# Transformer block: gated feed-forward layers, recurrent mixing and cross-attention

A Trainium2 kernel in Tile, and a series of changes to it. Each change is traced through the code, then its result is given.

The kernel runs a first gated feed-forward layer, a recurrent mixing stage, cross-attention and a second gated feed-forward layer over 256 tokens of width 2048. Weights stream in planned order through `weights`, one piece beyond the one in use: sync-queue DMAs load them, and ScalarE with VectorE or an accumulating DMA splits each piece into a float32r high part and a low remainder, so that TensorE adds three products per term in PSUM. Up-projection pieces are plain, mixed or fast; the last two use differences (`less`) or sums of operand blocks in place of plain blocks. Most operands live in 22 buffers of `slots`, accumulators in 8 PSUM banks, and pools opened by `scope` serve one phase each. Tile derives all waits from tile accesses, while `head`, `rest` and `late_sums` tie side work to numbered weight steps.

## The inputs

The reference program's inputs, by name, type and shape:

~~~text
x: float32 [1, 256, 2048]
mem: float32 [1, 256, 2048]
ffn1_norm: float32 [1, 2048]
ffn1_w_up: float32 [1, 2048, 11264]
ffn1_w_down: float32 [1, 5632, 2048]
mix_norm: float32 [1, 2048]
w_in: float32 [1, 2048, 10240]
b_gate: float32 [1, 2, 2048]
hgrn_lb_logits: float32 [2, 1024]
hgrn_norm: float32 [1, 1024]
conv_w: float32 [1, 4, 1024]
conv_b: float32 [1, 1024]
lru_wa: float32 [1, 8, 128, 128]
lru_ba: float32 [1, 1024]
lru_wx: float32 [1, 8, 128, 128]
lru_bx: float32 [1, 1024]
lru_lambda: float32 [1, 1024]
w_branch_a: float32 [1, 1024, 2048]
w_branch_b: float32 [1, 1024, 2048]
w_out: float32 [1, 2048, 2048]
xattn_norm: float32 [1, 2048]
mem_norm: float32 [1, 2048]
xattn_wq: float32 [1, 2048, 2048]
xattn_wkv: float32 [1, 2048, 4096]
xattn_wo: float32 [1, 2048, 2048]
ffn2_norm: float32 [1, 2048]
ffn2_w_up: float32 [1, 2048, 11264]
ffn2_w_down: float32 [1, 5632, 2048]
final_norm: float32 [2048]
~~~

## The kernel

This version passes the check below. Parts that the changes do not touch are left out, as marked.

~~~python
from contextlib import ExitStack, contextmanager
from itertools import count
import concourse.bass as bass
import concourse.tile as tile
from concourse import mybir
from concourse._compat import with_exitstack
F32 = mybir.dt.float32
F32R = mybir.dt.float32r
ACT = mybir.ActivationFunctionType
ALU = mybir.AluOpType
P = 128
T = 256
D = 2048
KT = D // P
DFF = 5632
FT = DFF // P
NG = DFF // 512
EPS = 1e-6
HEADS = 4
HD = D // HEADS
LEVELS = [1, 2, 4, 8, 16, 32, 64]
BACC = {"dynamic_dma_scratch_size": 1024}
VEC = {}
_at = 0
for _name, _n in [
    ("ffn1_norm", 16), ("mix_norm", 16), ("xattn_norm", 16), ("mem_norm", 16),
    ("ffn2_norm", 16), ("hgrn_norm", 8), ("lb0", 8), ("lb1", 8), ("lam", 8), ("conv_w", 32),
    ("conv_b", 8), ("ba", 8), ("bx", 8),
    ("ident", P), ("masks", 32 + 16 * 5),
]:
    VEC[_name] = (_at, _n)
    _at += _n
NVEC = _at
PAD = 16
def ffn_order(every=False):
    out = [(("mixed" if p > 5 else "fast") if every else "plain", 0, p) for p in range(8)]
    down = [("down", 0, 1, c, 0) for c in range(4)]
    for g in range(1, NG):
        if every:
            out += [("fast", g, p) for p in (1, 3, 4, 0, 2, 5, 6, 7)]
        elif g < 3:
            out += [(("mixed", "fast")[p % 2], g, p) for p in (0, 1, 2, 3, 5, 4, 7, 6)]
        else:
            out += [("mixed" if p == 0 or g == 3 and p == 6 else "fast", g, p)
                    for p in ((1, 3, 0, 4, 2, 6, 5, 7) if g == 3 else (1, 3, 4, 0, 2, 5, 6, 7))]
        if g > 2 and g % 2:
            down = [("down", g - 2, 2, c, b) for c in range(4) for b in (g - 2, g - 1)]
        n = 2 if g < 3 else 4
        out, down = out + down[:n], down[n:]
    return out + [("down", NG - 2, 2, c, b) for c in range(4) for b in (NG - 2, NG - 1)]
def adds(name, e):
    return name == "ffn1" and e[0] == "fast" and e[1] > 3 and e[2] in (3, 4, 5, 6)
def sums_ready(name, e):
    made = () if e[1] < 3 else (0, 5, 7) if e[1] % 2 else (0, 3, 5, 7)
    return name == "ffn2" and e[0] == "fast" and e[2] not in made
@with_exitstack
def block_kernel(ctx: ExitStack, tc: tile.TileContext, xT, xin, memT, vec, gfin, bgate, lruw, wu1, wd1, win, wv,
                 wg, wab, wout, wq, wk, wvm, wo, wu2, wd2, out_):
    nc = tc.nc
    pe, dve, act, sp = nc.tensor, nc.vector, nc.scalar, nc.sync
    def pool(name, bufs, **kw):
        return ctx.enter_context(tc.tile_pool(name=name, bufs=bufs, **kw))
# ... lines 63 to 66 left out
    slots = pool("slots", 22)
    small = pool("small", 2)
    psum = pool("psum", 8, space=bass.MemoryType.PSUM)
    kept = pool("kept", 1, space=bass.MemoryType.DRAM)
    scoped = {}
    @contextmanager
    def scope(**pools):
        with ExitStack() as inner:
            for name, bufs in pools.items():
                scoped[name] = inner.enter_context(tc.tile_pool(name=name, bufs=bufs, reuse_waits="tile"))
            yield
            for name in pools:
                del scoped[name]
    def slot(dt=F32, name="slot"):
        return slots.tile([P, 1024], dt, name=name, tag="slot")
    def t1(name="t1"):
        return scoped["tmp"].tile([P, T], F32, name=name, tag="t1")
    def bank(name="acc"):
        return psum.tile([P, 512], F32, name=name, tag="acc")
    vt = const.tile([P, NVEC], F32, name="vt")
    small_n = VEC["ident"][0]
    act.dma_start(vt[:, :small_n], vec[:, :small_n])
    def col(name, i=0, n=1):
        a = VEC[name][0] + i
        return vt[:, a:a + n]
    ones = const.tile([P, P], F32, name="ones")
    dve.memset(ones, 1.0)
    warm = bank("warm")
    for _ in range(16):
        pe.matmul(warm[:, :P], ones, ones, start=True, stop=True)
    eps = const.tile([P, 1], F32, name="eps")
    act.activation(eps, ones[:, :1], ACT.Copy, scale=EPS)
    xt = [const.tile([P, 4 * T], F32, name=f"x{q}") for q in range(4)]
    x = [xt[k // 4][:, (k % 4) * T:(k % 4 + 1) * T] for k in range(KT)]
    ident = col("ident", 0, P)
    done = {}
    def split(h, l, raw):
        done["high"] = act.activation(h, raw, ACT.Copy).ins
        done["low"] = dve.tensor_tensor(out=l, in0=raw, in1=h.bitcast(F32), op=ALU.subtract).ins
    def split_tiles():
        return hp.tile([P, 2048], F32R, name="h", tag="h"), lp.tile([P, 2048], F32R, name="l", tag="l")
    plan, ahead, made_ahead = [], [], []
    orders = {"ffn1": ffn_order(), "ffn2": ffn_order(every=True)}
    def plan_ffn(name, wu, wd):
        for e in orders[name]:
            src = wd[e[4], e[3]] if e[0] == "down" else wu[e[1], e[2]]
            kind = "fast" if e[0] == "fast" else "added" if e[:2] == ("mixed", 3) else "plain"
            if e[0] == "down" and 0 < e[4] < NG - 1 and e[4] % 2 == 0 and e[3] % 2:
                kind = "added"
            if adds(name, e):
                kind = "fast added"
            if sums_ready(name, e):
                kind = "ready"
                t = kept.tile([P, 2048], F32, name=f"t{e[1]}_{e[2]}")
                made_ahead.append((src, t))
                src = src, t
            plan.append(((name,) + e, src, kind))
    def plan_columns(name, w, which):
        plan.extend(((name, i), w[i], "plain") for i in which)
    def plan_rows(name, w, g):
        plan.extend(((name, g, kq), w[g, kq], "plain") for kq in range(w.shape[1]))
    plan_ffn("ffn1", wu1, wd1)
    first_middle = len(plan)
    for hf in range(2):
# ... lines 131 to 146 left out
    plan_ffn("ffn2", wu2, wd2)
    head, rest = [], {}
    def make_ahead(src, to):
        t = scoped["prep"].tile([P, 2048], F32, name="prep", tag="prep")
        nc.gpsimd.dma_start(t, src)
        yield
        b = [t[:, i * 512:(i + 1) * 512] for i in range(4)]
        with tc.issue_after(done["low"]):
            for o, x, y in ((1, 0, 1), (0, 0, 2), (2, 2, 1), (3, 3, 2)):
                dve.tensor_tensor(out=b[o], in0=b[x], in1=b[y], op=ALU.subtract)
        nc.gpsimd.dma_start(to, t)
        yield
    under_way = []
    def beside(i):
        if under_way and (i >= under_way[0][0] or "prep" not in scoped):
            next(under_way.pop(0)[1])
        if made_ahead and "prep" in scoped and i >= turn[0] and i < first_second - 4:
            turn[0] = i + (3 + len(made_ahead) % 2 if "scores" in scoped else 3 if len(made_ahead) % 3 else 2)
            steps = make_ahead(*made_ahead.pop(0))
            next(steps)
            under_way.append((i + (2 if "scores" in scoped else 3), steps))
    turn = [first_middle + 2]
    planned = count()
    in_turn = ExitStack()
    def weights(*key):
        while plan and len(ahead) < 2:
            i = next(planned)
            k, src, kind = plan.pop(0)
            if i == 0:
                in_turn.enter_context(tc.manual_schedule(engines={sp.engine, act.engine, dve.engine}))
            if i < len(head):
                head[i]()
            if plan and plan[0][2] == "added":
                begun.append(begin_added(plan[0][1]))
            ahead.append((k, prepare(src, kind, 4 if i < 4 else 1)))
            if i in rest:
                rest[i]()
            beside(i)
            if i == 7:
                in_turn.close()
        k, w = ahead.pop(0)
        assert k == key, (k, key)
        return w
    begun = []
    loads = count()
    def raw_tile():
        if "raw2" in scoped and next(loads) % 5 > 2:
            return scoped["raw2"].tile([P, 2048], F32, name="raw2", tag="raw2")
        return rawp.tile([P, 2048], F32, name="raw", tag="raw")
    def begin_added(src):
        raw = raw_tile()
        l = lp.tile([P, 2048], F32R, name="l", tag="l")
        sp.dma_start(raw, src)
        act.activation(l, raw, ACT.Copy, scale=-1.0)
        nc.gpsimd.dma_start(l, src, accum_op=ALU.add)
        return raw, l
    def prepare(src, kind, cuts=1):
        if kind == "added":
            raw, l = begun.pop(0)
            h = hp.tile([P, 2048], F32R, name="h", tag="h")
            done["high"] = act.activation(h, raw, ACT.Copy).ins
            return h, l
        raw = raw_tile()
        n = 2048 // cuts
        if kind == "plain":
            h, l = split_tiles()
            for a in range(0, 2048, n):
                sp.dma_start(raw[:, a:a + n], src[:, a:a + n])
                split(h[:, a:a + n], l[:, a:a + n], raw[:, a:a + n])
            return h, l
        if kind == "ready":
            src, t = src
            sp.dma_start(raw[:, 512:], src[:, 512:])
            td = raw_tile()
            sp.dma_start(td, t)
        else:
            sp.dma_start(raw, src)
            if "raw2" in scoped:
                td = raw_tile()
            else:
                td = scoped["wide"].tile([P, 2048], F32, name="td", tag="wide")
            two = [v[:, a:a + 1024].rearrange("p (i n) -> p i n", i=2) for v, a in ((td, 0), (raw, 512))]
            dve.tensor_tensor(out=two[0], in0=raw[:, None, :512].broadcast_to([P, 2, 512]), in1=two[1],
                              op=ALU.subtract)
            dve.tensor_tensor(out=td[:, 1024:1536], in0=raw[:, 1024:1536], in1=td[:, :512], op=ALU.subtract)
            dve.tensor_tensor(out=td[:, 1536:], in0=raw[:, 1536:], in1=td[:, 1024:1536], op=ALU.subtract)
        h, l = split_tiles()
        if kind != "fast added":
            split(h[:, 512:], l[:, 512:], raw[:, 512:])
        else:
            act.activation(l[:, 512:], raw[:, 512:], ACT.Copy, scale=-1.0)
            nc.gpsimd.dma_start(l[:, 512:], src[:, 512:], accum_op=ALU.add)
            done["high"] = act.activation(h[:, 512:], raw[:, 512:], ACT.Copy).ins
        th = hp.tile([P, 2048], F32R, name="h", tag="h")
        if "wide" in scoped:
            tl = scoped["wide"].tile([P, 2048], F32R, name="tl", tag="wide")
        else:
            tl = lp.tile([P, 2048], F32R, name="tl", tag="l")
        for a in (0, 1024):
            split(th[:, a:a + 1024], tl[:, a:a + 1024], td[:, a:a + 1024])
        return (h, l), (th, tl)
    def product(xs, *ws, late=()):
        accs = [bank() for _ in ws]
        def part(acc, w, ks):
            h, l = w
            for k in ks:
                pe.matmul(acc, h[:, k * P:(k + 1) * P], xs[k], start=k == 0, stop=False)
            flush(late)
            for k in ks:
                done["product"] = pe.matmul(acc[:, :T], l[:, k * P:(k + 1) * P], xs[k][:, :T], start=False,
                                            stop=k == KT - 1).ins
        parts = [range(KT)] if len(ws) == 1 else [range(KT - 4), range(KT - 4, KT)]
        for ks in parts:
            for acc, w in zip(accs, ws):
                part(acc, w, ks)
        return accs
    def two_ahead(xs, name, i, at, late=()):
        if i == at:
            both = product(xs, weights(name, i), weights(name, i + 1), late=late)
            two_ahead.next = both[1]
            return both[0]
        return two_ahead.next if i == at + 1 else product(xs, weights(name, i))[0]
    def rows_product(accs, xs, w, k0, first, last):
        terms = [(xs[k0 + j], t, j) for j in range(4) for t in range(2)]
        h, l = ([v[:, j * 512:(j + 1) * 512] for j in range(4)] for v in w)
        for x, t, j in terms:
            pe.matmul(accs[t], x[:, t * P:][:, :P], h[j], start=first and j == 0, stop=False)
            pe.matmul(accs[t], x[:, T + t * P:][:, :P], h[j], start=False, stop=False)
        for x, t, j in terms:
            done["product"] = pe.matmul(accs[t], x[:, t * P:][:, :P], l[j], start=False, stop=last and j == 3).ins
    def flush(late):
        while late:
            late.pop(0)()
    def summed(acc, out=None, by=None):
        lo = t1("lo")
        act.activation(lo, acc[:, T:], ACT.Copy)
        out = t1("sum") if out is None else out
        dve.tensor_tensor(out=out, in0=acc[:, :T], in1=lo, op=ALU.add)
        if by is not None:
            dve.tensor_tensor(out=out, in0=out, in1=by, op=ALU.mult)
        return out
    class Operands:
        def __init__(self):
            self.tiles = []
            self.cur = None
        def new(self):
            if len(self.tiles) % 2 == 0:
                self.cur = slot(F32R, "ops")
            t = self.cur[:, (len(self.tiles) % 2) * 512:][:, :512]
            self.tiles.append(t)
            return t
        def add(self, src, gain=None):
            t = self.new()
            if gain is None:
                act.activation(t[:, :T], src, ACT.Copy)
                dve.tensor_tensor(out=t[:, T:], in0=src, in1=t[:, :T].bitcast(F32), op=ALU.subtract)
            else:
                act.activation(t[:, :T], src, ACT.Copy, scale=gain)
                dve.scalar_tensor_tensor(out=t[:, T:], in0=src, scalar=gain, in1=t[:, :T].bitcast(F32),
                                         op0=ALU.mult, op1=ALU.subtract)
            return t
        def add_two(self, acc):
            a = self.new()
            self.new()
            ov = self.cur.rearrange("p (z s c) -> p z s c", z=2, s=2)
            av = acc.rearrange("p (z c) -> p z c", z=2)
            act.activation(ov[:, :, 0], av, ACT.Copy)
            dve.tensor_tensor(out=ov[:, :, 1], in0=av, in1=ov[:, :, 0].bitcast(F32), op=ALU.subtract)
    class Squares:
        def __init__(self):
            self.ss = None
        def add(self, src):
            if self.ss is None:
                self.ss = small.tile([P, T], F32, name="ss", tag="ss", bufs=1)
                act.activation(self.ss, src, ACT.Square)
            else:
                s = t1("sq")
                act.activation(s, src, ACT.Square)
                dve.tensor_tensor(out=self.ss, in0=self.ss, in1=s, op=ALU.add)
        def rstd(self):
            acc = bank()
            pe.matmul(acc[:, :T], ones, self.ss, start=True, stop=True)
            std = t1("std")
            act.activation(std, acc[:, :T], ACT.Sqrt, bias=eps, scale=1.0 / D)
            r = small.tile([P, T], F32, name="rstd", tag="rstd", bufs=2)
            dve.reciprocal(out=r, in_=std)
            return r
        def rstd_tokens(self):
            acc = bank()
            for t in range(2):
                pe.matmul(acc[:, t:t + 1], self.ss[:, t * P:(t + 1) * P], ones[:, :1], start=True, stop=True)
            std = small.tile([P, 2], F32, name="stdt", tag="stdt")
            act.activation(std, acc[:, :2], ACT.Sqrt, bias=eps, scale=1.0 / D)
            r = small.tile([P, 2], F32, name="rtok", tag="rtok")
            dve.reciprocal(out=r, in_=std)
            return r
    FFN1_POOLS = dict(wide=3, hd=1, xd=2)
    FFN2_POOLS = dict(wide=2, raw2=2, hid=1, hd=1)
    class TokenSquares:
        def __init__(self):
            self.ss = small.tile([P, 8 + PAD], F32, name="sst", tag="sst")[:, :8]
        def add(self, c, ts=range(2)):
            for t in ts:
                name = "hd" if "hd" in scoped else "tmp2"
                junk = scoped[name].tile([P, 512], F32, name="junk", tag=name)
                act.activation(junk, xt[c][:, t * 512:(t + 1) * 512], ACT.Square,
                               accum_out=self.ss[:, t * 4 + c:t * 4 + c + 1])
        def rstd_tokens(self, ts=range(2)):
            std = small.tile([P, 2], F32, name="stdt", tag="stdt")
            r = small.tile([P, 2], F32, name="rtok", tag="rtok")
            a, n = ts[0], len(ts)
            s, q = std[:, a:a + n], r[:, a:a + n]
            dve.tensor_reduce(out=s, in_=self.ss[:, 4 * a:4 * (a + n)].rearrange("p (t c) -> p t c", t=n),
                              axis=mybir.AxisListType.X, op=ALU.add)
            act.activation(s, s, ACT.Sqrt, bias=eps, scale=1.0 / D)
            dve.reciprocal(out=q, in_=s)
            return r
    def root_ready(x):
        root = small.tile([P, 1], F32, name="root", tag="root")
        act.activation(root, x[:, :1], ACT.Abs)
        act.activation(root, root, ACT.Sqrt)
    def by_feature(r):
        diag = t1("diag")
        for t in range(2):
            dve.tensor_scalar(out=diag[:, t * P:(t + 1) * P], in0=ident, scalar1=r[:, t:t + 1], scalar2=None,
                              op0=ALU.mult)
        acc = bank()
        pe.matmul(acc[:, :T], ones, diag, start=True, stop=True)
        o = small.tile([P, T], F32, name="rstd", tag="rstd", bufs=2)
        act.activation(o, acc[:, :T], ACT.Copy)
        return o
    def turned(tile, which=range(2)):
        accs = [bank() for _ in which]
        for y, acc in zip(which, accs):
            for z in range(2):
                for t in range(2):
                    pe.transpose(acc[:, z * T + t * P:][:, :P], tile[:, t * 512 + (2 * y + z) * P:][:, :P], ident)
        return accs
    def normed(ops, c, gain):
        accs = turned(xt[c])
        for m in range(4):
            ops.add(accs[m // 2][:, m % 2 * T:][:, :T], col(gain, 4 * c + m))
    BOTH = [2, 4, 6]
    xd = []
    def operand_pairs(src, gain, q, xg, out, every=False):
        for a in src:
            i = len(out)
            g = xg[:, i * 512:(i + 1) * 512]
            for z in range(2):
                act.activation(g[:, z * T:][:, :T], a[:, z * T:(z + 1) * T], ACT.Copy,
                               scale=col(gain, 4 * q + 2 * i + z))
            h, l = slot(F32R, "xh"), slot(F32R, "xl")
            split(h[:, :512], l[:, :512], g)
            less = None if i else (h[:, 512:768], l[:, 512:768])
            if every:
                less = None
                if q == 3:
                    if not i:
                        xd.append(slot(F32R, "xd"))
                    less = [xd[-1][:, a:a + 256] for a in (512 * i, 512 * i + 256)]
            elif 2 * q + i in BOTH:
                n = 512 * (BOTH.index(2 * q + i) % 2)
                if not n:
                    xd.append(scoped["xd"].tile([P, 1024], F32R, name="xd", tag="xd"))
                less = [xd[-1][:, a:a + 256] for a in (n, n + 256)]
            out.append(((h, l), less))
        def sums(which=((0, "less"), (0, "sums"), (1, "less"), (1, "sums"))):
            s = slot(name="xs")
            for i, ((h, l), less) in enumerate(out):
                a = [xg[:, i * 512 + j * P:][:, :P] for j in range(4)]
                def made(h, l, n, at, terms):
                    o = [s[:, at + j * P:][:, :P] for j in range(n)]
                    for j, (x, y, op) in enumerate(terms(o)):
                        dve.tensor_tensor(out=o[j], in0=x, in1=y, op=op)
                    split(h, l, s[:, at:at + n * P])
                if less and (i, "less") in which:
                    made(*less, 2, 0, lambda o: ((a[0], a[1], ALU.subtract), (a[2], a[3], ALU.subtract)))
                if (every or i or 2 * q in BOTH) and (i, "sums") in which:
                    if not every and not i and len(which) > 1:
                        s = slot(name="xs")
                    made(h[:, 512:], l[:, 512:], 4, 512 * i,
                         lambda o: ((a[1], a[3], ALU.add), (o[0], a[0], ALU.subtract),
                                    (a[1], a[0], ALU.subtract), (a[2], o[1], ALU.subtract)))
        return sums
    held = []
    def three(products, last=0, hold=False):
        for acc, (ah, al), (bh, bl), start, _ in products:
            pe.matmul(acc, ah, bh, start=start, stop=False)
            pe.matmul(acc, al, bh, start=False, stop=False)
        for acc, (ah, al), (bh, bl), _, stop in held + products[last:] + ([] if hold else products[:last]):
            pe.matmul(acc, ah, bl, start=False, stop=stop)
        held[:] = products[:last] if hold else []
    def part(pair, i, n):
        return [v[:, i * n:(i + 1) * n] for v in pair]
    PRODUCTS = {
# ... lines 442 to 446 left out
    def ffn(name, pairs, sq, then, begin=(), sums=()):
# ... lines 448 to 456 left out
        def activate(sg, gate, up, t):
            act.activation(sg, gate, ACT.Silu, scale=rstd[:, t:t + 1])
            dve.scalar_tensor_tensor(out=sg, in0=up, scalar=rstd[:, t:t + 1], in1=sg, op0=ALU.mult, op1=ALU.mult)
        def turn(g, hid):
            for y in range(2):
                acc = bank()
                for z in range(2):
                    for t in range(2):
                        pe.transpose(acc[:, z * T + t * P:][:, :P], hid[t][:, (2 * y + z) * P:][:, :P], ident)
                o = slot(F32R, "hidop")
                ov = o.rearrange("p (z s c) -> p z s c", z=2, s=2)
                av = acc.rearrange("p (z c) -> p z c", z=2)
                act.activation(ov[:, :, 0], av, ACT.Copy)
                dve.tensor_tensor(out=ov[:, :, 1], in0=av, in1=ov[:, :, 0].bitcast(F32), op=ALU.subtract)
                hids[2 * g + y] = o
        def tick():
            for i in range(len(late)):
                n, f = late.pop(0)
                if n > 1:
                    late.append((n - 1, f))
                else:
                    f()
        for at, e in enumerate(order):
# ... lines 480 to 482 left out
            if kind != "down":
# ... lines 484 to 496 left out
                if ends or last:
                    if ends or kind == "plain":
                        if "hid" in scoped:
                            ev = [scoped[n].tile([P, 1024], F32, name=n, tag=n) for n in ("hid", "hd")]
                            e0, e3, e1, e2 = (v[:, i:i + 512] for v in ev for i in (0, 512))
                        else:
                            ev = scoped["wide"].tile([P, 2048], F32, name="ev", tag="wide")
# ... lines 504 to 523 left out
            else:
# ... lines 525 to 527 left out
                for t in range(2):
# ... lines 529 to 534 left out
                    if block == first + n - 1:
                        o = xt[c][:, t * 512:(t + 1) * 512]
                        done["residual"] = dve.scalar_tensor_tensor(out=o, in0=accs["down"][t], scalar=0.5, in1=o,
                                                                    op0=ALU.mult, op1=ALU.add).ins
                        if block == NG - 1:
                            then(c, t)
# ... lines 541 to 544 left out
            tick()
    pairs1, sq1 = [], TokenSquares()
    xq, sums1 = {}, []
    def head_x(p):
        q = p // 2
        if p % 2 == 0:
            xq[q] = slot(name="xf"), slot(name="xg"), []
        src, xg, out = xq[q]
        a = p % 2 * 512
        sp.dma_start(src[:, a:a + 512], xT[:, p * 512:(p + 1) * 512])
        sums = operand_pairs([src[:, a:a + 512]], "ffn1_norm", q, xg, out)
        if p % 2:
            sums1.append(sums)
        pairs1.append(out[-1])
    def head_residual(i):
        for c in (2 * i, 2 * i + 1):
            for t in range(2):
                sp.dma_start(xt[c][:, t * 512:(t + 1) * 512], xin[t * P:(t + 1) * P, c * 512:(c + 1) * 512])
            sq1.add(c)
        if i:
            sp.dma_start(vt[:, small_n:NVEC], vec[:, small_n:])
    head += [lambda p=p: head_x(p) for p in range(8)]
    for i in range(2):
        rest[4 + i] = lambda i=i: head_residual(i)
    for q, i in enumerate((3, 7, 8, 9)):
        rest[i] = lambda q=q: sums1[q](((0, "less"), (1, "sums")))
    def late_sums(q):
        with tc.issue_after(done["low"]):
            sums1[q](((0, "sums"),))
    for q, i in ((1, 16), (2, 17), (3, 26)):
        rest[i] = lambda q=q: late_sums(q)
    par = const.tile([P, 96], F32, name="par")
    lb, oml, c8, nc8 = (par[:, i * 8:(i + 1) * 8] for i in range(4))
    w = [par[:, 32 + i * 8:40 + i * 8] for i in range(8)]
    def parameters():
        l0, l1, lam = col("lb0", 0, 8), col("lb1", 0, 8), col("lam", 0, 8)
        dve.tensor_tensor(out=w[0], in0=l0, in1=l1, op=ALU.max)
        dve.tensor_tensor(out=w[1], in0=l0, in1=w[0], op=ALU.subtract)
        dve.tensor_tensor(out=w[2], in0=l1, in1=w[0], op=ALU.subtract)
        act.activation(w[1], w[1], ACT.Exp)
        act.activation(w[2], w[2], ACT.Exp)
        dve.tensor_tensor(out=w[2], in0=w[1], in1=w[2], op=ALU.add)
        dve.reciprocal(out=w[2], in_=w[2])
        dve.tensor_tensor(out=lb, in0=w[1], in1=w[2], op=ALU.mult)
        dve.tensor_scalar(out=oml, in0=lb, scalar1=-1.0, scalar2=1.0, op0=ALU.mult, op1=ALU.add)
        act.activation(w[3], lam, ACT.Abs)
        act.activation(w[3], w[3], ACT.Exp, scale=-1.0)
        dve.tensor_scalar(out=w[4], in0=w[3], scalar1=2.0, scalar2=None, op0=ALU.add)
        dve.reciprocal(out=w[4], in_=w[4])
        dve.tensor_tensor(out=w[4], in0=w[3], in1=w[4], op=ALU.mult)
        dve.tensor_tensor(out=w[5], in0=w[4], in1=w[4], op=ALU.mult)
        dve.tensor_scalar(out=w[6], in0=w[5], scalar1=1.0 / 19, scalar2=None, op0=ALU.mult)
        for k in range(8, 0, -1):
            dve.scalar_tensor_tensor(out=w[6], in0=w[6], scalar=1.0 / (2 * k + 1), in1=w[5],
                                     op0=ALU.add, op1=ALU.mult)
        dve.scalar_tensor_tensor(out=w[6], in0=w[6], scalar=1.0, in1=w[4], op0=ALU.add, op1=ALU.mult)
        dve.tensor_scalar(out=w[7], in0=lam, scalar1=0.0, scalar2=None, op0=ALU.min)
        dve.scalar_tensor_tensor(out=w[7], in0=w[6], scalar=-2.0, in1=w[7], op0=ALU.mult, op1=ALU.add)
        dve.tensor_scalar(out=c8, in0=w[7], scalar1=8.0, scalar2=None, op0=ALU.mult)
        dve.tensor_scalar(out=nc8, in0=w[7], scalar1=-8.0, scalar2=None, op0=ALU.mult)
    xs2, sq2 = Operands(), TokenSquares()
    late2 = []
    def to_mix(c, t):
# ... lines 608 to 610 left out
        if c == 0:
            with tc.issue_after(done["residual"]):
                parameters()
        if c == 2:
            root_ready(xt[c])
        if c < 3:
            normed(xs2, c, "mix_norm")
        else:
            late2.append(lambda: normed(xs2, c, "mix_norm"))
    with scope(**FFN1_POOLS):
        ffn("ffn1", pairs1, sq1, to_mix)
    middle = ExitStack()
    middle.enter_context(scope(tmp=8, tmp2=2))
    parts = middle.enter_context(ExitStack())
    parts.enter_context(scope(scores=1, extra=2, prep=1))
    xs = xs2.tiles
    side = []
    def pump(n):
        while n > 0 and side:
            try:
                with tc.issue_after(done["product"]):
                    n -= n if next(side[0]) else 1
            except StopIteration:
                side.pop(0)
    def heads(t):
        return t.rearrange("p (h t) -> p h t", h=4)
    Q, F, G, XB, GB = ({} for _ in range(5))
    v = [scoped["extra"].tile([P, 1024], F32, name=f"v{t}", tag="extra") for t in range(2)]
    rs = {}
    def proj(i):
        acc = two_ahead(xs, "in", i, 8, late2)
        if not rs:
            rs["t"] = sq2.rstd_tokens()
            rs["f"] = by_feature(rs["t"])
        return acc
    def unit_silu(to, base, i):
        hf, h = divmod(i, 4)
        if h == 0:
            to[hf] = slot(name="silu")
        s = summed(proj(base + i), by=rs["f"])
        o = heads(to[hf])[:, h]
        act.activation(o, s, ACT.Sigmoid)
        dve.tensor_tensor(out=o, in0=o, in1=s, op=ALU.mult)
    def unit_f(i):
        hf, h = divmod(i, 4)
        if h == 0:
            F[hf] = slot(name="f")
        s = summed(proj(8 + i), by=rs["f"])
        o = heads(F[hf])[:, h]
        act.activation(s, s, ACT.Sigmoid)
        dve.tensor_scalar(out=o, in0=s, scalar1=oml[:, i:i + 1], scalar2=lb[:, i:i + 1], op0=ALU.mult, op1=ALU.add)
    def unit_plain(to, base, i):
        hf, h = divmod(i, 4)
        if h == 0:
            to[hf] = slot(name="plain")
        summed(proj(base + i), out=heads(to[hf])[:, h], by=rs["f"])
    vacc = {}
    def unit_v(g, kq):
        if kq == 0:
            vacc[g] = [bank(), bank()]
        rows_product(vacc[g], xs, weights("v", g, kq), 4 * kq, kq == 0, kq == 3)
        if kq == 3:
            for t in range(2):
                act.activation(v[t][:, g * 512:(g + 1) * 512], vacc[g][t], ACT.Copy, scale=rs["t"][:, t:t + 1])
# ... lines 675 to 689 left out
    Y = {}
    S = scoped["scores"].tile([P, 3 * 512], F32, name="S", tag="S")
    dve.memset(S[:, :1024], 0.0)
    def hgrn(hf):
# ... lines 694 to 761 left out
        for pair in range(2):
# ... lines 763 to 777 left out
            std = scoped["tmp2"].tile([P, 512], F32, name="ostd", tag="part")
# ... lines 779 to 789 left out
    def room():
        while under_way:
            next(under_way.pop(0)[1])
        parts.close()
        parts.enter_context(scope(prep=3))
        return
        yield
# ... lines 797 to 856 left out
    def branch_a():
        for h in range(8):
            ys.add(heads(Y["a", h // 4])[:, h % 4])
            yield
# ... lines 861 to 868 left out
    def merge(c, accs):
        m = slot(name="merge")
        for t in range(2):
            o = m[:, t * 512:(t + 1) * 512]
            g = [gates[2 * c + b][:, t * 512:(t + 1) * 512] for b in range(2)]
            dve.tensor_tensor(out=o, in0=accs[0][t], in1=g[0], op=ALU.mult)
            dve.tensor_tensor(out=g[1], in0=accs[1][t], in1=g[1], op=ALU.mult)
            dve.tensor_tensor(out=o, in0=o, in1=g[1], op=ALU.add)
        def turn():
            for acc in turned(m):
                merged.add_two(acc)
        late.append(turn)
# ... lines 881 to 889 left out
    def to_residual(c, accs):
        for t in range(2):
            o = xt[c][:, t * 512:(t + 1) * 512]
            dve.tensor_tensor(out=o, in0=accs[t], in1=o, op=ALU.add)
    xs3, sq3 = Operands(), TokenSquares()
    for c in range(4):
        accs = [bank(), bank()]
# ... lines 897 to 900 left out
        if c == 2:
            root_ready(xt[c])
        sq3.add(c)
        late.append(lambda c=c: normed(xs3, c, "xattn_norm"))
    qs = Operands()
    ms, sqm = Operands(), Squares()
    for m in range(KT):
        acc = two_ahead(xs3.tiles, "q", m, 0, late)
        if m == 0:
            rstd = by_feature(sq3.rstd_tokens())
            dve.tensor_scalar(out=rstd, in0=rstd, scalar1=HD ** -0.5, scalar2=None, op0=ALU.mult)
        qs.add(summed(acc, by=rstd))
        for i in range(2 * m, 2 * m + 2) if m < 4 else (m + 4,) if m < 12 else ():
            if i % 4 == 0:
                mt = slot(name="mem")
                sp.dma_start(mt, memT[:, i * T:(i + 4) * T])
            mk = heads(mt)[:, i % 4]
            ms.add(mk, col("mem_norm", i))
            sqm.add(mk)
    ks = Operands()
    for m in range(KT):
        acc = two_ahead(ms.tiles, "k", m, 0)
        if m == 0:
            rmem, rmtok = sqm.rstd(), sqm.rstd_tokens()
        ks.add(summed(acc, by=rmem))
    probs = {}
    def scores(h):
        p = slot(name="p")
        pv = p.rearrange("p (t m) -> p t m", t=4)
        for t in range(2):
            acc = bank()
            for j in range(4):
                d = h * 4 + j
                a, b = t * P, T + t * P
                pe.matmul(acc, qs.tiles[d][:, a:a + P], ks.tiles[d], start=(j == 0), stop=False)
                pe.matmul(acc[:, :T], qs.tiles[d][:, b:b + P], ks.tiles[d][:, :T], start=False, stop=(j == 3))
            s = summed(acc, out=pv[:, t])
            st = small.tile([P, 4], F32, name="st", tag="st", bufs=4)
            dve.tensor_reduce(out=st[:, 0:1], in_=s, axis=mybir.AxisListType.X, op=ALU.max)
            dve.tensor_scalar(out=st[:, 1:2], in0=st[:, 0:1], scalar1=-1.0, scalar2=None, op0=ALU.mult)
            act.activation(s, s, ACT.Exp, bias=st[:, 1:2], accum_out=st[:, 2:3])
            dve.reciprocal(out=st[:, 3:4], in_=st[:, 2:3])
            dve.tensor_scalar(out=s, in0=s, scalar1=st[:, 3:4], scalar2=None, op0=ALU.mult)
            yield
        acc = bank()
        for mt in range(2):
            for t in range(2):
                pe.transpose(acc[:, mt * T + t * P:][:, :P], pv[:, t, mt * P:(mt + 1) * P], ident)
        ps = slot(F32R, "ps")
        psv = ps.rearrange("p (m t) -> p m t", m=2)
        av = acc.rearrange("p (m t) -> p m t", m=2)
        act.activation(psv[:, :, :T], av, ACT.Copy)
        dve.tensor_tensor(out=psv[:, :, T:], in0=av, in1=psv[:, :, :T].bitcast(F32), op=ALU.subtract)
        probs[h] = ps
        yield
    side += [scores(h) for h in range(HEADS)]
    vs = {}
    for g in range(4):
# ... lines 959 to 962 left out
        for t in range(2):
            s = slot(F32R, "vs")
            f = scoped["tmp2"].tile([P, 512], F32, name="vf", tag="part")
            act.activation(f, accs[t], ACT.Copy, scale=rmtok[:, t:t + 1])
            act.activation(s[:, :512], f, ACT.Copy)
            dve.tensor_tensor(out=s[:, 512:], in0=f, in1=s[:, :512].bitcast(F32), op=ALU.subtract)
            vs[g, t] = s
    pump(1 << 30)
# ... lines 971 to 981 left out
    def to_ffn(c):
        out = []
        sums2.append(operand_pairs(turned(xt[c]), "ffn2_norm", c, slot(name="xg"), out, every=True))
        pairs2.extend(out)
        if c < 2:
            sums2.pop(0)()
    out3 = []
    def to_ffn_half(y):
        if not y:
            out3.append(slot(name="xg"))
            out3.append([])
        sums = operand_pairs(turned(xt[3], [y]), "ffn2_norm", 3, *out3, every=True)
        pairs2.append(out3[1][-1])
        if y:
            sums2.extend(lambda n=n: sums(((0, n), (1, n))) for n in ("less", "sums"))
# ... lines 997 to 1032 left out
    def columns(w):
        k, m = w.shape
        return np.ascontiguousarray(w.reshape(k // P, P, m // P, P).transpose(2, 1, 0, 3)).reshape(m // P, P, k)
    def rows(w):
        m = w.shape[1]
        w = w.reshape(-1, 4, P, m // 512, 512).transpose(3, 0, 2, 1, 4)
        return np.ascontiguousarray(w).reshape(m // 512, -1, P, 2048)
    def up(w):
        w = w.reshape(8, 2, P, 2, NG, 512)[:, :, :, ::-1]
        return np.ascontiguousarray(w.transpose(4, 0, 2, 1, 3, 5)).reshape(NG, 8, P, 2048)
    def down(w):
        w = w.reshape(NG, 4, P, 4, 512)
        return np.ascontiguousarray(w.transpose(0, 3, 2, 1, 4)).reshape(NG, 4, P, 2048)
    def by_turns(u, v):
        return np.ascontiguousarray(np.stack([t.reshape(-1, 4, 512) for t in (u, v)], axis=2)).reshape(-1, 2 * D)
    def features(t):
        return np.ascontiguousarray(t[0].T.reshape(KT, P, T).transpose(1, 0, 2)).reshape(P, KT * T)
    def vector(t):
        return t.reshape(-1, P).T
    vec = np.zeros((P, NVEC), np.float32)
    def put(name, t):
        at, n = VEC[name]
        vec[:, at:at + n] = t
# ... lines 1056 to 1085 left out
def kernel(**inputs):
# ... lines 1087 to 1091 left out
    args = [
        nc.dram_tensor(n, t.shape, mybir.dt.from_np(t.dtype), kind="ExternalInput").ap() for n, t in arrays.items()
    ]
    args.append(nc.dram_tensor("out", (T, D), F32, kind="ExternalOutput").ap())
# ... lines 1096 to 1099 left out
def unlayout(o):
    return o.reshape(1, T, D)
~~~

## The check

Each version is built for the chip and then run in the instruction-level simulator with its race detector on. The run must end, and the outputs must be finite and agree with the reference within bounds. A version can fail by a data race (a PSUM bank conflict among them), a semaphore race, a deadlock, NaN or inf, wrong values, a read of memory that it has not written, or a refusal by the build. The simulator fills memory that was never written with NaN and refuses most reads of bytes that still belong to an earlier tile. Tile gives a tile its slot at its first write; tiles of one tag take their slots in the order in which the code first writes them, while other ready work may be reordered; a deadlock over slots is found when the kernel is built.

## Change 1, to the kernel above

~~~diff
--- before.py
+++ after.py
@@ -32,24 +32,37 @@
     _at += _n
 NVEC = _at
 PAD = 16
+FIRST = [
+    "p0 p1 p2 p3 p4 p5 p6 p7",
+    "m0 f1 m2 f3 f5 m4 f7 m6",
+    "m0 f1 m2 f3 f5 m4 f7 m6",
+    "f1 f3 M0 f4 f2 M6 f5 f7",
+    "f1 a3 f0 a4 f2 a5 a6 f7",
+    "f1 a3 f0 a4 f2 a5 a6 f7",
+    "f1 a3 f0 a4 f2 a5 a6 f7",
+    "f1 a3 f0 a4 f2 a5 a6 f7",
+    "f1 a3 f0 a4 f2 a5 a6 f7",
+    "f1 a3 f0 a4 f2 a5 a6 f7",
+    "f1 a3 f0 a4 f2 a5 a6 f7",
+]
+KINDS = {"p": "plain", "m": "mixed", "M": "mixed", "f": "fast", "a": "fast"}
+def first(g):
+    return [(KINDS[e[0]], g, int(e[1])) for e in FIRST[g].split()]
 def ffn_order(every=False):
-    out = [(("mixed" if p > 5 else "fast") if every else "plain", 0, p) for p in range(8)]
+    out = [("mixed" if p > 5 else "fast", 0, p) for p in range(8)] if every else first(0)
     down = [("down", 0, 1, c, 0) for c in range(4)]
     for g in range(1, NG):
         if every:
             out += [("fast", g, p) for p in (1, 3, 4, 0, 2, 5, 6, 7)]
-        elif g < 3:
-            out += [(("mixed", "fast")[p % 2], g, p) for p in (0, 1, 2, 3, 5, 4, 7, 6)]
         else:
-            out += [("mixed" if p == 0 or g == 3 and p == 6 else "fast", g, p)
-                    for p in ((1, 3, 0, 4, 2, 6, 5, 7) if g == 3 else (1, 3, 4, 0, 2, 5, 6, 7))]
+            out += first(g)
         if g > 2 and g % 2:
             down = [("down", g - 2, 2, c, b) for c in range(4) for b in (g - 2, g - 1)]
         n = 2 if g < 3 else 4
         out, down = out + down[:n], down[n:]
     return out + [("down", NG - 2, 2, c, b) for c in range(4) for b in (NG - 2, NG - 1)]
 def adds(name, e):
-    return name == "ffn1" and e[0] == "fast" and e[1] > 3 and e[2] in (3, 4, 5, 6)
+    return name == "ffn1" and e[0] == "fast" and f"a{e[2]}" in FIRST[e[1]]
 def sums_ready(name, e):
     made = () if e[1] < 3 else (0, 5, 7) if e[1] % 2 else (0, 3, 5, 7)
     return name == "ffn2" and e[0] == "fast" and e[2] not in made
@@ -110,7 +123,7 @@
     def plan_ffn(name, wu, wd):
         for e in orders[name]:
             src = wd[e[4], e[3]] if e[0] == "down" else wu[e[1], e[2]]
-            kind = "fast" if e[0] == "fast" else "added" if e[:2] == ("mixed", 3) else "plain"
+            kind = "fast" if e[0] == "fast" else "added" if name == "ffn1" and e[0] == "mixed" and f"M{e[2]}" in FIRST[e[1]] else "plain"
             if e[0] == "down" and 0 < e[4] < NG - 1 and e[4] % 2 == 0 and e[3] % 2:
                 kind = "added"
             if adds(name, e):
@@ -192,6 +205,8 @@
     def raw_tile():
         if "raw2" in scoped and next(loads) % 5 > 2:
             return scoped["raw2"].tile([P, 2048], F32, name="raw2", tag="raw2")
+        if "raw1" in scoped and next(loads) % 4 == 3:
+            return scoped["raw1"].tile([P, 2048], F32, name="raw1", tag="raw1")
         return rawp.tile([P, 2048], F32, name="raw", tag="raw")
     def begin_added(src):
         raw = raw_tile()
@@ -317,7 +332,7 @@
             self.ss = None
         def add(self, src):
             if self.ss is None:
-                self.ss = small.tile([P, T], F32, name="ss", tag="ss", bufs=1)
+                self.ss = scoped["norms"].tile([P, T], F32, name="ss", tag="ss", bufs=1)
                 act.activation(self.ss, src, ACT.Square)
             else:
                 s = t1("sq")
@@ -328,7 +343,7 @@
             pe.matmul(acc[:, :T], ones, self.ss, start=True, stop=True)
             std = t1("std")
             act.activation(std, acc[:, :T], ACT.Sqrt, bias=eps, scale=1.0 / D)
-            r = small.tile([P, T], F32, name="rstd", tag="rstd", bufs=2)
+            r = scoped["norms"].tile([P, T], F32, name="rstd", tag="rstd")
             dve.reciprocal(out=r, in_=std)
             return r
         def rstd_tokens(self):
@@ -340,7 +355,7 @@
             r = small.tile([P, 2], F32, name="rtok", tag="rtok")
             dve.reciprocal(out=r, in_=std)
             return r
-    FFN1_POOLS = dict(wide=3, hd=1, xd=2)
+    FFN1_POOLS = dict(wide=3, hd=1, xd=2, raw1=1)
     FFN2_POOLS = dict(wide=2, raw2=2, hid=1, hd=1)
     class TokenSquares:
         def __init__(self):
@@ -372,7 +387,7 @@
                               op0=ALU.mult)
         acc = bank()
         pe.matmul(acc[:, :T], ones, diag, start=True, stop=True)
-        o = small.tile([P, T], F32, name="rstd", tag="rstd", bufs=2)
+        o = scoped["norms"].tile([P, T], F32, name="rstd", tag="rstd")
         act.activation(o, acc[:, :T], ACT.Copy)
         return o
     def turned(tile, which=range(2)):
@@ -386,7 +401,7 @@
         accs = turned(xt[c])
         for m in range(4):
             ops.add(accs[m // 2][:, m % 2 * T:][:, :T], col(gain, 4 * c + m))
-    BOTH = [2, 4, 6]
+    BOTH = [0, 2, 4, 6]
     xd = []
     def operand_pairs(src, gain, q, xg, out, every=False):
         for a in src:
@@ -573,6 +588,17 @@
             sums1[q](((0, "sums"),))
     for q, i in ((1, 16), (2, 17), (3, 26)):
         rest[i] = lambda q=q: late_sums(q)
+    def first_sums():
+        (h, l), _ = pairs1[0]
+        s = slot(name="xs")
+        a, o = ([s[:, n + j * P:][:, :P] for j in range(4)] for n in (0, 512))
+        with tc.issue_after(done["low"]):
+            dve.tensor_tensor(out=s[:, :512], in0=h[:, :512].bitcast(F32), in1=l[:, :512].bitcast(F32), op=ALU.add)
+            for j, (x, y, op) in enumerate(((a[1], a[3], ALU.add), (o[0], a[0], ALU.subtract),
+                                            (a[1], a[0], ALU.subtract), (a[2], o[1], ALU.subtract))):
+                dve.tensor_tensor(out=o[j], in0=x, in1=y, op=op)
+            split(h[:, 512:], l[:, 512:], s[:, 512:])
+    rest[33] = first_sums
     par = const.tile([P, 96], F32, name="par")
     lb, oml, c8, nc8 = (par[:, i * 8:(i + 1) * 8] for i in range(4))
     w = [par[:, 32 + i * 8:40 + i * 8] for i in range(8)]
@@ -620,9 +646,9 @@
     with scope(**FFN1_POOLS):
         ffn("ffn1", pairs1, sq1, to_mix)
     middle = ExitStack()
-    middle.enter_context(scope(tmp=8, tmp2=2))
+    middle.enter_context(scope(tmp=6, tmp2=1, norms=2))
     parts = middle.enter_context(ExitStack())
-    parts.enter_context(scope(scores=1, extra=2, prep=1))
+    parts.enter_context(scope(scores=1, extra=2, prep=2))
     xs = xs2.tiles
     side = []
     def pump(n):
@@ -907,9 +933,9 @@
     for m in range(KT):
         acc = two_ahead(xs3.tiles, "q", m, 0, late)
         if m == 0:
-            rstd = by_feature(sq3.rstd_tokens())
-            dve.tensor_scalar(out=rstd, in0=rstd, scalar1=HD ** -0.5, scalar2=None, op0=ALU.mult)
-        qs.add(summed(acc, by=rstd))
+            rtok = sq3.rstd_tokens()
+            dve.tensor_scalar(out=rtok, in0=rtok, scalar1=HD ** -0.5, scalar2=None, op0=ALU.mult)
+        qs.add(summed(acc))
         for i in range(2 * m, 2 * m + 2) if m < 4 else (m + 4,) if m < 12 else ():
             if i % 4 == 0:
                 mt = slot(name="mem")
~~~

This change drives first-FFN order from a FIRST table, makes piece 0 fast in later groups with first_sums, adds raw1, moves ss and rstd to norms, resizes the middle pools, and rescales rtok instead of each query. Two things are to be checked: whether the query factors held in rtok reach the softmax scores, and whether every raw1 tile gets its single buffer without a cyclic wait.

`rtok = sq3.rstd_tokens()` holds one factor per token, and the next line multiplies it by `HD ** -0.5`, about 1/22.6 for HD = 512. Each query operand is then `qs.add(summed(acc))`, where `by` is None, so it holds the bare projection. `scores(h)` multiplies `qs.tiles[d]` by `ks.tiles[d]`, forms `s = summed(acc, out=pv[:, t])` and applies `ACT.Exp` with `bias=st[:, 1:2]` and no `scale`. Only the key side is normalised, through `by=rmem`. The exponent therefore lacks the query's inverse root mean square and the 1/22.6. Subtracting the maximum cancels an added constant, not a factor, so the softmax weights come out wrong.

In the first FFN, `raw_tile` gives `raw1` to loads 3, 7, 11 and so on, while `td` comes from `wide`. A plain or fast tile is read inside its own `prepare`. An added tile is loaded one piece early, with at most two further loads before its high copy. All readers of one `raw1` tile thus precede the next write, four loads later. That wait points backwards, so the run ends, with wrong attention.

Verdict: it gives wrong values.

Result: the version gave wrong values.

~~~text
output 0 (1, 256, 2048): relative error 1.278e-01 (under 2e-2 is asked for); farthest at (0, 1, 2012): 1.3395100831985474 for -0.1924949288368225
~~~

## Change 2, to the kernel above

~~~diff
--- before.py
+++ after.py
@@ -41,7 +41,7 @@
         elif g < 3:
             out += [(("mixed", "fast")[p % 2], g, p) for p in (0, 1, 2, 3, 5, 4, 7, 6)]
         else:
-            out += [("mixed" if p == 0 or g == 3 and p == 6 else "fast", g, p)
+            out += [("mixed" if g == 3 and p in (0, 6) else "fast", g, p)
                     for p in ((1, 3, 0, 4, 2, 6, 5, 7) if g == 3 else (1, 3, 4, 0, 2, 5, 6, 7))]
         if g > 2 and g % 2:
             down = [("down", g - 2, 2, c, b) for c in range(4) for b in (g - 2, g - 1)]
@@ -243,7 +243,8 @@
         else:
             tl = lp.tile([P, 2048], F32R, name="tl", tag="l")
         for a in (0, 1024):
-            split(th[:, a:a + 1024], tl[:, a:a + 1024], td[:, a:a + 1024])
+            done["high"] = act.activation(th[:, a:a + 1024], td[:, a:a + 1024], ACT.Copy).ins
+        done["low"] = dve.tensor_tensor(out=tl, in0=td, in1=th.bitcast(F32), op=ALU.subtract).ins
         return (h, l), (th, tl)
     def product(xs, *ws, late=()):
         accs = [bank() for _ in ws]
@@ -386,7 +387,7 @@
         accs = turned(xt[c])
         for m in range(4):
             ops.add(accs[m // 2][:, m % 2 * T:][:, :T], col(gain, 4 * c + m))
-    BOTH = [2, 4, 6]
+    BOTH = [0, 2, 4, 6]
     xd = []
     def operand_pairs(src, gain, q, xg, out, every=False):
         for a in src:
@@ -571,7 +572,7 @@
     def late_sums(q):
         with tc.issue_after(done["low"]):
             sums1[q](((0, "sums"),))
-    for q, i in ((1, 16), (2, 17), (3, 26)):
+    for q, i in ((1, 16), (2, 17), (3, 26), (0, 33)):
         rest[i] = lambda q=q: late_sums(q)
     par = const.tile([P, 96], F32, name="par")
     lb, oml, c8, nc8 = (par[:, i * 8:(i + 1) * 8] for i in range(4))
~~~

This change makes piece 0 fast in first-FFN groups past the third, adds 0 to BOTH, schedules late_sums for quarter 0 at 33, and writes tl in one subtraction. Two things are to be checked: whether slots can serve every later tile while the first xg lives until step 33, and whether the sums in pairs1[0] are written before a fast piece 0 reads them.

Each quarter keeps one `xg`, two `xh` and two `xl`: 4 + 8 + 8 = 20 of 22 slots. The `xh` and `xl` serve every later group; the `xg` tiles now live until steps 33, 16, 17 and 26. Group 0 ends at step 7, and `turn` puts its hidden values into two `hidop` slots for the down pieces at steps 16, 17, 26 and 27. All 22 are taken when `late_sums(1)` at step 16 writes its `xs`.

That call itself would release the second `xg`; the other three wait for `xs` tiles later in the tag's order. Only the `hidop` pair remains, held until step 27. Group 1's `turn` transposes into two banks, but its `hidop` writes stand behind `xs`, so two of eight banks stay taken. Group 2's products, steps 18 to 25, run out of banks; their weights keep the `h` tiles, and the splits for steps 26 and 27 queue behind. The circle closes.

The sums of step 33 precede step 43, the first fast piece 0, so that place is in order.

Verdict: it deadlocks.

Result: the version deadlocked.

~~~text
DeadlockException: Deadlock detected!
Tile xs_876 (needed by I-877, InstTensorTensor from kernel.py::421) is waiting for a slot of tag 'slot' of pool 'slots' (bufs=22); all of that tag's slots are held by hidop_657, hidop_665, xg_178, xg_253, xg_358, xg_460, xh_182, xh_205, xh_257, xh_303, xh_362, xh_412, xh_464, xh_501, xl_183, xl_206, xl_258, xl_304, xl_363, xl_413, xl_465, xl_502.
Tile acc_1058 (needed by I-1069, InstMatmult from kernel.py::435) is waiting for a slot of tag 'acc' (without tag= or offset=, a tile's tag is its name) of pool 'psum' (bufs=8); all of that tag's slots are held by acc_1006, acc_1007, acc_1008, acc_1009, acc_1034, acc_1042, acc_1056, acc_1057.
[cut]
~~~

## Change 3, to the kernel above

~~~diff
--- before.py
+++ after.py
@@ -573,6 +573,17 @@
             sums1[q](((0, "sums"),))
     for q, i in ((1, 16), (2, 17), (3, 26)):
         rest[i] = lambda q=q: late_sums(q)
+    def first_sums():
+        (h, l), _ = pairs1[0]
+        s = slot(name="xs")
+        a, o = ([s[:, n + j * P:][:, :P] for j in range(4)] for n in (0, 512))
+        with tc.issue_after(done["low"]):
+            dve.tensor_tensor(out=s[:, :512], in0=h[:, :512].bitcast(F32), in1=l[:, :512].bitcast(F32), op=ALU.add)
+            for j, (x, y, op) in enumerate(((a[1], a[3], ALU.add), (o[0], a[0], ALU.subtract),
+                                            (a[1], a[0], ALU.subtract), (a[2], o[1], ALU.subtract))):
+                dve.tensor_tensor(out=o[j], in0=x, in1=y, op=op)
+            split(h[:, 512:], l[:, 512:], s[:, 512:])
+    rest[33] = first_sums
     par = const.tile([P, 96], F32, name="par")
     lb, oml, c8, nc8 = (par[:, i * 8:(i + 1) * 8] for i in range(4))
     w = [par[:, 32 + i * 8:40 + i * 8] for i in range(8)]
~~~

This change adds first_sums, run at step 33, which rebuilds the first operand from its high and low halves and writes its sums into columns 512 onward of h and l. Two things are to be checked: whether slots has a buffer for xs at that step, and whether every later piece that reads columns 512 onward of pairs1[0] finds the operand its kind expects.

The four `xg` tiles are last read by the sums at steps 3, 16, 17 and 26. At step 33 `slots` carries eight `xh`, eight `xl` and the four `hidop` tiles of groups 1 and 2, whose down pieces start at step 36. The new `xs` is the 21st of 22, so it gets a buffer.

`BOTH = [2, 4, 6]` lacks 0, so `less` of piece 0 is `(h[:, 512:768], l[:, 512:768])`. At step 3 `sums1[0]` writes a0 - a1 and a2 - a3 there. `ffn_order` keeps piece 0 mixed in groups 1 to 10, the kind these differences are made for; it is never fast in the first FFN.

`split(h[:, 512:], l[:, 512:], s[:, 512:])` then puts a1 + a3 into columns 512 to 639 and a1 + a3 - a0 into 640 to 767. The pieces 0 of steps 8, 18 and 30 are traced earlier and read the differences. From step 43 on, groups 4 to 10 multiply by sums instead. Every byte is written and ordered, but seven groups' up values for the first 128 tokens are wrong.

Verdict: it gives wrong values.

Result: the version gave wrong values.

~~~text
output 0 (1, 256, 2048): relative error 6.041e-01 (under 2e-2 is asked for); farthest at (0, 104, 2): -3.096388339996338 for 2.5328447818756104
~~~

## Change 4, to the kernel above

~~~diff
--- before.py
+++ after.py
@@ -32,17 +32,30 @@
     _at += _n
 NVEC = _at
 PAD = 16
+FIRST = [
+    "p0 p1 p2 p3 p4 p5 p6 p7",
+    "m0 f1 m2 f3 f5 m4 f7 m6",
+    "m0 f1 m2 f3 f5 m4 f7 m6",
+    "f1 f3 M0 f4 f2 M6 f5 f7",
+    "f1 a3 f0 a4 f2 a5 a6 f7",
+    "f1 a3 f0 a4 f2 a5 a6 f7",
+    "f1 a3 f0 a4 f2 a5 a6 f7",
+    "f1 a3 f0 a4 f2 a5 a6 f7",
+    "f1 a3 f0 a4 f2 a5 a6 f7",
+    "f1 a3 f0 a4 f2 a5 a6 f7",
+    "f1 a3 f0 a4 f2 a5 a6 f7",
+]
+KINDS = {"p": "plain", "m": "mixed", "M": "mixed", "f": "fast", "a": "fast"}
+def first(g):
+    return [(KINDS[e[0]], g, int(e[1])) for e in FIRST[g].split()]
 def ffn_order(every=False):
-    out = [(("mixed" if p > 5 else "fast") if every else "plain", 0, p) for p in range(8)]
+    out = [("mixed" if p > 5 else "fast", 0, p) for p in range(8)] if every else first(0)
     down = [("down", 0, 1, c, 0) for c in range(4)]
     for g in range(1, NG):
         if every:
             out += [("fast", g, p) for p in (1, 3, 4, 0, 2, 5, 6, 7)]
-        elif g < 3:
-            out += [(("mixed", "fast")[p % 2], g, p) for p in (0, 1, 2, 3, 5, 4, 7, 6)]
         else:
-            out += [("mixed" if p == 0 or g == 3 and p == 6 else "fast", g, p)
-                    for p in ((1, 3, 0, 4, 2, 6, 5, 7) if g == 3 else (1, 3, 4, 0, 2, 5, 6, 7))]
+            out += first(g)
         if g > 2 and g % 2:
             down = [("down", g - 2, 2, c, b) for c in range(4) for b in (g - 2, g - 1)]
         n = 2 if g < 3 else 4
@@ -243,7 +256,8 @@
         else:
             tl = lp.tile([P, 2048], F32R, name="tl", tag="l")
         for a in (0, 1024):
-            split(th[:, a:a + 1024], tl[:, a:a + 1024], td[:, a:a + 1024])
+            done["high"] = act.activation(th[:, a:a + 1024], td[:, a:a + 1024], ACT.Copy).ins
+        done["low"] = dve.tensor_tensor(out=tl, in0=td, in1=th.bitcast(F32), op=ALU.subtract).ins
         return (h, l), (th, tl)
     def product(xs, *ws, late=()):
         accs = [bank() for _ in ws]
@@ -386,7 +400,7 @@
         accs = turned(xt[c])
         for m in range(4):
             ops.add(accs[m // 2][:, m % 2 * T:][:, :T], col(gain, 4 * c + m))
-    BOTH = [2, 4, 6]
+    BOTH = [0, 2, 4, 6]
     xd = []
     def operand_pairs(src, gain, q, xg, out, every=False):
         for a in src:
@@ -571,7 +585,7 @@
     def late_sums(q):
         with tc.issue_after(done["low"]):
             sums1[q](((0, "sums"),))
-    for q, i in ((1, 16), (2, 17), (3, 26)):
+    for q, i in ((1, 16), (2, 17), (3, 26), (0, 33)):
         rest[i] = lambda q=q: late_sums(q)
     par = const.tile([P, 96], F32, name="par")
     lb, oml, c8, nc8 = (par[:, i * 8:(i + 1) * 8] for i in range(4))
~~~

This change takes the first FFN's piece order from a FIRST table, with piece 0 fast past group 3, adds 0 to BOTH, schedules late_sums for quarter 0 at 33, and writes tl in one subtraction. Two things are to be checked: whether the sums in pairs1[0] precede every fast piece 0, and whether slots can serve every tile while the first xg lives until step 33.

In groups 4 to 10, `f0` stands third, so the first fast piece 0 is step 42. `late_sums(0)` is traced with step 33, and with 0 in `BOTH` the mixed piece 0 of step 30 reads its differences from `xd`. The code therefore places the sums ahead of every fast piece 0.

The price is the first `xg`, now held until step 33. With the other three `xg`, eight `xh` and eight `xl`, 20 of 22 slots are taken. `turn` fills the last two with group 0's `hidop` tiles, which the down pieces at steps 16, 17, 26 and 27 need. `late_sums(1)` at step 16 asks for a 23rd slot for `xs`.

Its own completion would free one `xg`, and the rest wait for later `xs` tiles of the same tag, so only step 27 can release a slot. Meanwhile group 1's `turn` holds two of eight banks, because its `hidop` writes come after `xs`. Group 2's products exhaust the other banks, their `h` tiles stay held, and the weights of steps 26 and 27 cannot be split. Each waits for the next: a deadlock.

Verdict: it deadlocks.

Result: the version deadlocked.

~~~text
DeadlockException: Deadlock detected!
Tile xs_876 (needed by I-877, InstTensorTensor from kernel.py::434) is waiting for a slot of tag 'slot' of pool 'slots' (bufs=22); all of that tag's slots are held by hidop_657, hidop_665, xg_178, xg_253, xg_358, xg_460, xh_182, xh_205, xh_257, xh_303, xh_362, xh_412, xh_464, xh_501, xl_183, xl_206, xl_258, xl_304, xl_363, xl_413, xl_465, xl_502.
Tile acc_1058 (needed by I-1069, InstMatmult from kernel.py::448) is waiting for a slot of tag 'acc' (without tag= or offset=, a tile's tag is its name) of pool 'psum' (bufs=8); all of that tag's slots are held by acc_1006, acc_1007, acc_1008, acc_1009, acc_1034, acc_1042, acc_1056, acc_1057.
[cut]
~~~
